# A change to a kernel

A Trainium2 kernel in Tile. Each change is traced through the code before it is run; then its result is given, and at the end why.

## The inputs

From the reference program:

~~~python
D_MODEL = 1024
BATCH = 1
SEQ = 1024
DEPTH = 1
DEC_BATCH = 8
DEC_SEQ = 4
PAST_LEN = 8192
PAGE_SIZE = 128
D_MIX = D_MODEL
D_SSD = D_MIX // 2
SSD_HEAD_DIM = 64
SSD_HEADS = D_SSD // SSD_HEAD_DIM
SSD_GROUPS = 2
SSD_STATE = 128
SSD_CONV_W = 4
SSD_CHUNK = 128
SSD_CONV_DIM = D_SSD + 2 * SSD_GROUPS * SSD_STATE
D_S5 = D_MIX - D_SSD
S5_CH = 16
S5_GROUPS = D_S5 // S5_CH
S5_STATE = 64
S5_DT_MIN = 0.001
S5_DT_MAX = 0.1
SSD_DT_MIN = 0.001
SSD_DT_MAX = 0.1
D_FF = -(-8 * D_MODEL // (3 * 256)) * 256
IN_PROJ = D_SSD + SSD_CONV_DIM + SSD_HEADS + D_S5
N_ADA = 6
EPS = 1e-6
kernel_name = "hymba_ssd_s5_adaln_decode_step"
~~~

The reference program's inputs, by name, type and shape:

~~~text
x_prompt: float32 [1, 1024, 1024]
x_sample: float32 [8, 4, 1024]
c_prompt: float32 [1, 1024]
c_sample: float32 [8, 1024]
state_ssd: float32 [1, 8, 8, 64, 128]
state_conv: float32 [1, 8, 3, 1024]
state_s5_re: float32 [1, 8, 32, 64]
state_s5_im: float32 [1, 8, 32, 64]
w_ada: float32 [1, 1024, 6144]
b_ada: float32 [1, 6144]
norm1_g: float32 [1, 1024]
w_in: float32 [1, 1024, 2056]
conv_w: float32 [1, 4, 1024]
conv_b: float32 [1, 1024]
ssd_dt_bias: float32 [1, 8]
ssd_A_log: float32 [1, 8]
ssd_D: float32 [1, 8]
ssd_norm_g: float32 [1, 512]
s5_A_re: float32 [1, 32, 64]
s5_A_im: float32 [1, 32, 64]
s5_log_step: float32 [1, 32]
s5_B_re: float32 [1, 32, 64, 16]
s5_B_im: float32 [1, 32, 64, 16]
s5_C_re: float32 [1, 32, 16, 64]
s5_C_im: float32 [1, 32, 16, 64]
s5_D: float32 [1, 512]
w_glu: float32 [1, 512, 512]
b_glu: float32 [1, 512]
w_out: float32 [1, 1024, 1024]
norm2_g: float32 [1, 1024]
w_ffn_gate: float32 [1, 1024, 2816]
w_ffn_up: float32 [1, 1024, 2816]
w_ffn_down: float32 [1, 2816, 1024]
w_ada_f: float32 [1024, 2048]
b_ada_f: float32 [2048]
normf_g: float32 [1024]
~~~

## The kernel

This version passes the check below. Parts that the changes do not touch are left out, as marked.

~~~python
import numpy as np
import concourse.bass as bass
from concourse import mybir
F32 = mybir.dt.float32
F32R = mybir.dt.float32r
I32 = mybir.dt.int32
AF = mybir.ActivationFunctionType
ALU = mybir.AluOpType
PSUM = bass.MemoryType.PSUM
DRAM = bass.MemoryType.DRAM
BL = ((0, 384), (384, 384), (768, 288))
NF = 22
GROUPS = (4, 4, 4, 4, 3, 3)
CST = {}
_o = 0
for _n, _w in (("ident", 128), ("mle", 128), ("sel", 9), ("smq", 2), ("msle", 32), ("msgt", 32),
               ("mgt", 128), ("dmask", 16), ("same", 8), ("scmask", 64)):
    CST[_n] = (_o, _w)
    _o += _w
    if _n == "msgt":
        CST1 = _o
CSTW = _o
PAR = {}
_o = 0
for _n, _w in (("b_ada", 64), ("gs", 64), ("conv_w", 32), ("conv_b", 8), ("D", 4), ("norm_g", 4), ("b_glu", 4),
               ("s5_D", 4), ("dt_bias", 8), ("A_log", 8), ("cT", 72),
               ("h0re", 128), ("h0im", 128), ("cs", 192)):
    PAR[_n] = (_o, _w)
    _o += _w
    if _n == "A_log":
        PAR1 = _o
PARW = _o
EXP_C = [1.0 / 5040, 1.0 / 720, 1.0 / 120, 1.0 / 24, 1.0 / 6, 0.5, 1.0]
MAGIC = 12582912.0
MAN = {mybir.EngineType.PE}
MAN0 = {mybir.EngineType.PE, mybir.EngineType.DVE, mybir.EngineType.Activation, mybir.EngineType.Pool}
def build(tc, nc, A, O):
    V, S, G, T, SY = nc.vector, nc.scalar, nc.gpsimd, nc.tensor, nc.sync
    mult, add, sub = ALU.mult, ALU.add, ALU.subtract
    uid = [0]
    def nm(p):
        uid[0] += 1
        return f"{p}_{uid[0]}"
    stack = []
    def pool(name, side="left", **k):
        p = tc.tile_pool(name=name, bufs=k.pop("bufs", 1), side=side, **k)
        h = p.__enter__()
        stack.append((name, p))
        return h
    def close(name):
        for i in range(len(stack) - 1, -1, -1):
            if stack[i][0] == name:
                stack.pop(i)[1].__exit__(None, None, None)
                return
    cp = pool("const")
    st = pool("stream")
    ub = pool("ub")
    s5c = pool("s5c", side="right")
    pap = pool("psa", space=PSUM)
    phase = {}
    def psum_phase(n, mm, ps):
        if phase:
            close("ps" + phase["n"])
        phase.update(n=n, mm=mm, ps=ps, pool=pool("ps" + n, space=PSUM))
# ... lines 65 to 67 left out
    def store(o, i):
        return S.dma_start(o, i)
    def dma(o, i):
        if anchor[0] is None:
            return SY.dma_start(o, i)
        with tc.issue_after(anchor[0].ins):
            return SY.dma_start(o, i)
    def tl(p, shape, tag, dt=F32, bufs=1):
        return p.tile(shape, dt, tag=tag, name=nm(tag), bufs=bufs)
    def ps(shape=(128, 512)):
        return phase["pool"].tile(list(shape), F32, tag="ps", name=nm("ps"), bufs=phase["ps"])
    def psm():
        return phase["pool"].tile([128, 512], F32, tag="mm", name=nm("mm"), bufs=phase["mm"])
    def tt(e, o, a, b, op):
        e.tensor_tensor(o, a, b, op)
    def ts(o, a, s1, s2=None, o0=mult, o1=add, e=None):
        if s2 is None:
            (e or V).tensor_scalar(o, a, s1, None, o0)
        else:
            (e or V).tensor_scalar(o, a, s1, s2, o0, o1)
    def stt(o, a, s, b, o0, o1):
        V.scalar_tensor_tensor(o, a, s, b, o0, o1)
    def act(o, a, f, bias=0.0, scale=1.0):
        S.activation(o, a, f, bias=bias, scale=scale)
    def mm(o, l, r, start=True, stop=True):
        T.matmul(o, l, r, start=start, stop=stop)
    cst = tl(cp, [128, CST1], "cst")
# ... lines 95 to 97 left out
    C = {n: cst[:, o:o + w] if o < CST1 else cst2[:, o - CST1:o - CST1 + w] for n, (o, w) in CST.items()}
    P = {n: par[:, o:o + w] if o < PAR1 else par2[:, o - PAR1:o - PAR1 + w] for n, (o, w) in PAR.items()}
    ones = tl(cp, [128, 128], "ones")
# ... lines 101 to 104 left out
    mod = tl(cp, [128, 64, 9], "mod")
    def raw_tile():
        return tl(st, [128, 2048], "raw", bufs=2)
    def split_w(raw, lo_eng):
        out = []
        for h in range(2):
            hi = tl(st, [128, 1024], "wh", F32R, bufs=2)
            lo = tl(st, [128, 1024], "wl", F32R, bufs=2)
            r = raw[:, 1024 * h:1024 * h + 1024]
            act(hi, r, AF.Copy)
            tt(lo_eng[h] if type(lo_eng) is tuple else lo_eng, lo, r, hi.bitcast(F32), sub)
            out.append((hi, lo))
        return out
    def pair(src, lo_eng=G):
        raw = raw_tile()
        dma(raw, src)
        return split_w(raw, lo_eng)
    def group(o, wk, rk):
        n = len(wk)
        for s in range(3):
            for k in range(n):
                w = wk[k][1 if s == 2 else 0]
                r = rk[k][1 if s == 1 else 0]
                mm(o, w, r, start=(s == 0 and k == 0), stop=(s == 2 and k == n - 1))
    def ada_load(m0, n, p, tag, bufs):
        raw = tl(p, [128, 1024 * n], tag, bufs=bufs).rearrange("p (k c) -> p k c", k=8)
        ld = dma(raw, A["w_ada"][m0 // 2].rearrange("p (k c) -> p k c", c=256)[:, :, 128 * (m0 % 2):128 * (m0 % 2 + n)])
        return raw, ld
    def ada_mm(raw, n, pt="pa"):
        pa = pap.tile([128, 512], F32, tag=pt, name=nm("pa"), bufs=1)
        for kk in range(2):
            for j in range(4):
                mm(pa[32 * j:32 * j + 32, 0:128 * n], cs[:, 2 * j + kk, :], raw[:, 2 * j + kk, :],
                   start=(kk == 0), stop=(kk == 1))
        sb = tl(cp, [128, 256], "adasb", bufs=2)
        act(sb[:, 0:128 * n], pa[:, 0:128 * n], AF.Copy)
        return pa, sb
    def ada_fin(m0, n, pa, sb):
        for h in range(n):
            mm(pa[:, 256 + 16 * h:265 + 16 * h], sb[:, 128 * h:128 * h + 128], C["sel"])
        o = pa[:, 256:256 + 16 * n].rearrange("p (h r) -> p h r", r=16)[:, :, 0:9]
        d = mod[:, m0:m0 + n, :]
        sh = [128, n, 9]
        if n == 1:
            ts(d, o, c1[:, m0:m0 + 1], P["gs"][:, m0:m0 + 1], add, mult)
        else:
            tt(V, d, o, c1[:, m0:m0 + n].unsqueeze(2).to_broadcast(sh), add)
            tt(V, d, d, P["gs"][:, m0:m0 + n].unsqueeze(2).to_broadcast(sh), mult)
    def ada(m0, n, p, tag, bufs, pt="pa"):
        raw, ld = ada_load(m0, n, p, tag, bufs)
        ada_fin(m0, n, *ada_mm(raw, n, pt))
        return ld
    ada_next = [16]
    def ada_more(n):
        for _ in range(n):
            if ada_next[0] < 64:
                ada(ada_next[0], 1, st, "arw", 1)
                ada_next[0] += 1
    ada_raw = [None]
    ada_open = [None]
    def ada_a():
        m = ada_next[0]
        if ada_raw[0] is not None:
            ada_open[0] = (m, 1) + ada_mm(ada_raw[0], 1)
            m = ada_next[0] = m + 1
        ada_raw[0] = ada_load(m, 1, st, "arw", 1)[0] if m < 64 else None
    def ada_b():
        ada_fin(*ada_open[0])
    def rsqrt(o, ssq, n, scale):
        ms = tl(cp, [128, 9], "rq_m", bufs=2)[:, 0:n]
        t = tl(cp, [128, 9], "rq_t", bufs=2)[:, 0:n]
        it = tl(cp, [128, 9], "rq_i", I32, bufs=2)[:, 0:n]
        ts(ms, ssq, scale, 1e-6, mult, add)
        V.tensor_scalar(it, ms.bitcast(I32), 1, None, ALU.logical_shift_right)
        V.tensor_scalar(it, it, -1, 0x5F3759DF, mult, add)
        y = it.bitcast(F32)
        for r in range(3):
            stt(t, y, -0.5, y, mult, mult)
            tt(V, t, t, ms, mult)
            stt(o if r == 2 else y, t, 1.5, y, add, mult)
    def nbt(pt="nb"):
        return pap.tile([128, 512], F32, tag=pt, name=nm("nb"), bufs=1)
    def rstd_bcast(accs, w, pt):
        p1 = nbt(pt)
        n = -(-w // 128)
        for c in range(n):
            for i, acc in enumerate(accs):
                mm(p1[:, 384 + 2 * c:385 + 2 * c], acc[:, 128 * c:128 * c + 128], ones[:, 0:1],
                   start=(i == 0), stop=(i == len(accs) - 1))
        rs = tl(cp, [128, 3], "rs", bufs=2)[:, 0:n]
        rsqrt(rs, p1[:, 384:384 + 2 * n].rearrange("p (c z) -> p c z", z=2)[:, :, 0], n, 1.0 / 1024)
        for c in range(n):
            mm(p1[:, 128 * c:128 * c + 128], rs[:, c:c + 1].to_broadcast([128, 128]), ident)
        return p1
    def norm_mod(b, k, d, x, rstd, ia, ib, w):
        wp = w if b < 2 else 256
        stt(d[:, 0:wp], x[:, 0:wp], mod[:, ia + k, 0:1], rstd[:, 0:wp], mult, mult)
        if b == 2:
            a = mod[:, ia + k, 1:9].unsqueeze(2).to_broadcast([128, 8, 4])
            bb = mod[:, ib + k, 1:9].unsqueeze(2).to_broadcast([128, 8, 4])
            dv = d[:, 256:288].rearrange("p (b l) -> p b l", l=4)
            tt(V, d[:, 256:288], x[:, 256:288], rstd[:, 256:288], mult)
            tt(V, dv, dv, a, mult)
            tt(V, dv, dv, bb, add)
    def bias_hl(b, k, d, ib, hi, lo, w, full, e):
        wp = w if b < 2 else 256
        bs = mod[:, ib + k, 0:1]
        if full:
            act(d[:, 0:wp], d[:, 0:wp], AF.Identity, bias=bs)
            act(hi, d, AF.Copy)
            tt(e, lo, d, hi.bitcast(F32), sub)
        else:
            act(hi, d, AF.Identity, bias=bs)
            stt(lo, d, bs, hi.bitcast(F32), add, sub)
    def sq_acc(acc, src, w, first, e, p=None, bufs=2):
        if first:
            if w % 128:
                V.memset(acc[:, w:384], 0.0)
            act(acc[:, 0:w], src, AF.Square)
        else:
            sq = tl(p or cp, [128, 384], "sq", bufs=bufs)
            act(sq[:, 0:w], src, AF.Square)
            tt(e, acc[:, 0:w], acc[:, 0:w], sq[:, 0:w], add)
    def ub_tiles(b):
        w = BL[b][1]
        return (tl(ub, [128, 8, w], f"uh{b}", F32R), tl(ub, [128, 8, w], f"ul{b}", F32R))
    xp = pool("xp")
    wdt = tl(xp, [128, 8, 32], "wdt")
    xTv = A["xT"].rearrange("k p t -> p k t")
    XB = []
    AR = []
    def ada_ld(k):
        raw = tl(xp, [128, 2048], "araw", bufs=3).rearrange("p (k c) -> p k c", k=8)
        for h in range(2):
            m = k + 8 * h
            ld = dma(raw[:, :, 128 * h:128 * h + 128],
                     A["w_ada"][m // 2].rearrange("p (k c) -> p k c", c=256)[:, :, 128 * (m % 2):128 * (m % 2) + 128])
        AR.append(raw)
        return ld
    def x_ld(b):
        c0, w = BL[b]
        xb = tl(xp, [128, 8, w], f"xb{b}")
        for h in range(4):
            dma(xb[:, 2 * h:2 * h + 2, :], xTv[:, 2 * h:2 * h + 2, c0:c0 + w])
        XB.append(xb)
    x_ld(0)
    dma(par, A["par"][:, 0:PAR1])
# ... lines 252 to 266 left out
    def ada_do(k, fin):
        if fin:
            pa, sb = ast[k]
            for h in range(2):
                mm(pa[:, 256 + 16 * h:265 + 16 * h], sb[:, 128 * h:128 * h + 128], C["sel"])
            o = pa[:, 256:288].rearrange("p (h r) -> p h r", r=16)[:, :, 0:9]
            d, c, g = mod[:, k:k + 9:8, :], c1[:, k:k + 9:8], P["gs"][:, k:k + 9:8]
            sh = [128, 2, 9]
            tt(V, d, o, c.unsqueeze(2).to_broadcast(sh), add)
            tt(V, d, d, g.unsqueeze(2).to_broadcast(sh), mult)
        else:
            ast[k] = ada_mm(AR[k], 2)
    def prep_a(b, k):
        c0, w = BL[b]
        xk = XB[b][:, k, :]
        tt(G if b == 2 else V, xk, xk, RB[b], mult)
    def prep_m(b, k):
        xk = XB[b][:, k, :]
        wp = BL[b][1] if b < 2 else 256
        ak, bk = mod[:, 8 + k, :], mod[:, k, :]
        if b == 1:
            act(xk, xk, AF.Identity, bias=bk[:, 0:1], scale=ak[:, 0:1])
        else:
            ts(xk[:, 0:wp], xk[:, 0:wp], ak[:, 0:1], bk[:, 0:1])
        if b == 2:
            dv = xk[:, 256:288].rearrange("p (b l) -> p b l", l=4)
            for v, op in ((ak, mult), (bk, add)):
                tt(V, dv, dv, v[:, 1:9].unsqueeze(2).to_broadcast([128, 8, 4]), op)
    def prep_h(b, k):
        act(U[b][0][:, k, :], XB[b][:, k, :], AF.Copy)
    def prep_l(b, k):
        tt(V if b == 1 else G, U[b][1][:, k, :], XB[b][:, k, :], U[b][0][:, k, :].bitcast(F32), sub)
    og = {}
    def u_mm(b, k):
        w = BL[b][1]
        for hh, p in ((0, 0), (0, 2), (1, 0), (1, 2), (0, 1), (1, 1)):
            mm(og[hh, b][:, 0:w], W0[hh][1 if p == 2 else 0][:, 128 * k:128 * k + 128],
               U[b][1 if p == 1 else 0][:, k, :], start=(k == 0 and p == 0), stop=(k == 7 and p == 1))
    def dt_mm(b, k):
        for j in range(3):
            n = 32 if b == 2 and j == 2 else 128
            mm(pd[32 * j:32 * j + 32, 128 * b:128 * b + n], wdt[:, k, :], XB[b][:, k, 128 * j:128 * j + n],
               start=(k == 0 and b == 0), stop=(k == 7 and b == 2))
    sacc = {}
    def stat_sq(b, k0, k1):
        c0, w = BL[b]
        if k0 == 0:
            sacc[b] = [tl(xp, [128, 384], "acc", bufs=4) for e in range(2)]
        for k in range(k0, k1):
            e = (0, 1, 0, 1, 0, 1, 0, 0)[k]
            sq_acc(sacc[b][e], XB[b][:, k, :], w, k < 2, (V, G)[e], xp, 4)
        if k1 == 8:
            tt(V, sacc[b][0], sacc[b][0], sacc[b][1], add)
    def stat_mm(b):
        for c in range(3):
            mm(PQ[2][:, 384 + 6 * b + 2 * c:385 + 6 * b + 2 * c], sacc[b][0][:, 128 * c:128 * c + 128], ones[:, 0:1])
    def stat_r(b, n):
        rs = tl(cp, [128, 9], "rs", bufs=2)[:, 0:3 * n]
        rsqrt(rs, PQ[2][:, 384 + 6 * b:384 + 6 * b + 6 * n].rearrange("p (c z) -> p c z", z=2)[:, :, 0], 3 * n, 1.0 / 1024)
        return rs
    def stat_b(b, rs):
        w = BL[b][1]
        for c in range(3):
            mm(PQ[b][:, 128 * c:128 * c + 128], rs[:, c:c + 1].to_broadcast([128, 128]), ident)
        xk = XB[b][:, 0, :]
        tt(V, xk, xk, PQ[b][:, 0:w], mult)
        rb = tl(xp, [128, w], f"rb{b}")
        act(rb, PQ[b][:, 0:w], AF.Copy)
        RB.append(rb)
        og[1, b] = ps()
    RB = []
    U = [ub_tiles(b) for b in range(3)]
    dtraw = tl(cp, [128, 9, 8], "dtraw")
    with tc.manual_schedule(engines=MAN0):
        V.memset(cs, 0.0)
        act(cs, cs, AF.Silu)
        PQ = [ps() for b in range(3)]
        for b in range(3):
            og[0, b] = psm()
        pd = nbt()
        for b in range(2):
            stat_sq(b, 0, 8)
            stat_mm(b)
        tt(V, c1, P["b_ada"], C["scmask"], add)
        act(cs[:, :, 0:9], P["cT"].rearrange("p (k r) -> p k r", r=9), AF.Silu)
        rs = stat_r(0, 2)
        W0 = split_w(raw0, (V, G))
        ada_do(0, False)
        stat_b(0, rs[:, 0:3])
        ada_do(0, True)
        prep_m(0, 0)
        prep_h(0, 0)
        stat_b(1, rs[:, 3:6])
        prep_m(1, 0)
        prep_h(1, 0)
        prep_l(0, 0)
        prep_l(1, 0)
        prep_a(0, 1)
        prep_a(1, 1)
        u_mm(0, 0)
        stat_sq(2, 0, 2)
        ada_do(1, False)
        u_mm(1, 0)
        stat_sq(2, 2, 8)
        ada_do(1, True)
        dt_mm(0, 0)
        dt_mm(1, 0)
        prep_m(1, 1)
        prep_h(1, 1)
        prep_m(0, 1)
        ada_do(2, False)
        prep_h(0, 1)
        prep_l(1, 1)
        prep_l(0, 1)
        prep_a(0, 2)
        prep_a(1, 2)
        stat_mm(2)
        ada_do(2, True)
        rs = stat_r(2, 1)
        for k in range(1, 11):
            n, m = k + 1, k - 3
            if k < 8:
                u_mm(0, k)
            if n < 8:
                prep_m(1, n)
                prep_h(1, n)
                prep_m(0, n)
            if k < 6:
                ada_do(k + 2, False)
            if k < 8:
                u_mm(1, k)
            if k == 1:
                stat_b(2, rs)
            if 0 <= m + 1 < 8:
                prep_m(2, m + 1)
# ... lines 402 to 416 left out
            if k < 6:
                ada_do(k + 2, True)
            if m >= 0:
                u_mm(2, m)
                dt_mm(2, m)
    og = [og[hh, b] for hh in range(2) for b in range(3)]
    pt = nbt("pa")
    for b in range(3):
        nj = 3 if b < 2 else 2
        ds = tl(cp, [128, 384], "sq", bufs=2)[:, 0:128]
        V.memset(ds, 0.0)
        act(ds[0:32 * nj, :], pd[0:32 * nj, 128 * b:128 * b + 128], AF.Copy)
        if b == 2:
            V.tensor_copy(ds[64:96, :].rearrange("p (j t) -> p j t", j=4),
                          pd[64:96, 256:288].unsqueeze(1).to_broadcast([32, 4, 32]))
        T.transpose(pt[:, 128 * b:128 * b + 128], ds, ident)
    for b in range(3):
        V.tensor_copy(dtraw[:, 3 * b:3 * b + 3, :],
                      pt[:, 128 * b:128 * b + 96].rearrange("p (j r) -> p j r", r=32)[:, :, 0:8])
    close("xp")
    dt = tl(cp, [128, 9, 8], "dt")
    dA = tl(cp, [128, 9, 8], "dA")
    dec = tl(cp, [128, 9, 8], "dec")
    eAt = tl(cp, [128, 64], "eAt")
    eAs = tl(cp, [128, 64], "eAs")
    tmp = tl(st, [128, 1024], "arw")
    xq, e1, z1, z2 = (tmp[:, 72 * i:72 * i + 72].rearrange("p (c h) -> p c h", h=8) for i in range(4))
    def bc9(a):
        return a.unsqueeze(1).to_broadcast([128, 9, 8])
# ... lines 446 to 470 left out
    p1 = nbt("pa")
# ... lines 472 to 483 left out
    def s16(tag):
        return tl(s5c, [128, 16], tag)
# ... lines 486 to 512 left out
    PIC = 3.1415925
# ... lines 514 to 540 left out
    tt(V, fim, ta, tn, mult)
    def cmul(e, ore, oim, ar, ai, br, bi, t1, t2, conj=False):
        tt(e, t1, ar, br, mult)
        tt(e, t2, ai, bi, mult)
        tt(e, ore, t1, t2, add if conj else sub)
        tt(e, t1, ar, bi, mult)
        tt(e, t2, ai, br, mult)
        tt(e, oim, t1, t2, sub if conj else add)
    pt1 = tl(s5c, [128, 4, 16], "pt1")
    pt2 = tl(s5c, [128, 4, 16], "pt2")
    def pwr(lo, hi):
        return pw[:, lo:hi, 0, :], pw[:, lo:hi, 1, :]
    def powmul(lo, n, base):
        a = pwr(lo - base, lo - base + n)
        o = pwr(lo, lo + n)
        sh = [128, n, 16]
        br = pw[:, base, 0, :].unsqueeze(1).to_broadcast(sh)
        bi = pw[:, base, 1, :].unsqueeze(1).to_broadcast(sh)
        cmul(V, o[0], o[1], a[0], a[1], br, bi, pt1[:, 0:n], pt2[:, 0:n])
# ... lines 560 to 570 left out
    def unit(re, im):
        tt(V, ta, re, re, mult)
        tt(V, tb, im, im, mult)
        tt(V, ta, ta, tb, add)
        ts(ta, ta, -0.5, 1.5)
        tt(V, re, re, ta, mult)
        tt(V, im, im, ta, mult)
    def csq(ore, oim, re, im):
        tt(V, ta, re, re, mult)
        tt(V, tb, im, im, mult)
        tt(V, tn, re, im, mult)
        tt(V, ore, ta, tb, sub)
        ts(oim, tn, 2.0)
# ... lines 584 to 605 left out
    u5d = drp.tile([4, 128, 1152], F32, tag="u5d", name="u5d")
    kd = drp.tile([4, 128, 240], F32, tag="kd", name="kd")
    xad = drp.tile([8, 128, 1056], F32, tag="xad", name="xad")
    zd = drp.tile([2, 128, 1056], F32, tag="zd", name="zd")
    ygd = drp.tile([512, 8, 136], F32, tag="ygd", name="ygd")
    def s5_params(q):
# ... lines 612 to 615 left out
        BT = tl(s5, [128, 2, 4, 128], "BT", bufs=2)
# ... lines 617 to 629 left out
        CP = tl(s5, [128, 2, 4, 9, 16], "CP", bufs=2)
# ... lines 631 to 643 left out
        BD = tl(s5, [128, 2, 4, 32], "BD")
# ... lines 645 to 652 left out
        ks = tl(s5, [128, 240], "ks")
# ... lines 654 to 661 left out
        W = tl(s5, [128, 2, 4, 128], "W", bufs=2)
# ... lines 663 to 673 left out
    def s5_run(q, prm):
# ... lines 675 to 698 left out
        H = tl(s5, [128, 2, 4, 137], "H")
# ... lines 700 to 730 left out
    def wk8(w):
        return [(w[0][:, 128 * k:128 * k + 128], w[1][:, 128 * k:128 * k + 128]) for k in range(8)]
    def in_group(w, b):
        o = psm()
        uh, ul = U[b]
        group(o[:, 0:BL[b][1]], wk8(w), [(uh[:, k, :], ul[:, k, :]) for k in range(8)])
        return o
# ... lines 738 to 777 left out
    def z_tile(m, w):
        for b, (c0, wd) in enumerate(BL):
            o = in_group(w, b)
            zs = tl(cp, [128, 384], "sq", bufs=2)
            act(zs[:, 0:wd], o[:, 0:wd], AF.Silu)
            dma(zd[m][:, c0:c0 + wd], zs[:, 0:wd])
        ada_more(2)
# ... lines 785 to 788 left out
    ws = pair(A["w_in"][1], V)
# ... lines 790 to 795 left out
    ws = pair(A["w_in"][2], G)
# ... lines 797 to 807 left out
        ws = pair(A["w_in"][4 + i], G)
# ... lines 809 to 822 left out
    ws = pair(A["w_in"][3], G)
    def z_unit(h, b):
        c0, wd = BL[b]
        o = in_group(ws[h], b)
        act(yT[:, 2 + h, c0:c0 + wd], o[:, 0:wd], AF.Copy)
    ST = {}
    def ct(c, shape, tag, bufs):
        if c == 8:
            return tl(sd, shape, tag + "8")
        return tl(sd, shape, tag, bufs=bufs)
    def ssd_r(c, eng):
# ... lines 834 to 839 left out
        for g in range(2):
            r = []
            for p, d in enumerate((dAh.bitcast(F32), dAl) if c < 8 else (dA,)):
                R = tl(sd, [128, 4, 128], "R", F32R if c < 8 else F32, bufs=4)[0:n, :, 0:n]
# ... lines 844 to 847 left out
    def turn(o, x):
        if o.shape[0] == 128:
            T.transpose(o, x, ident)
        else:
            mm(o, x, ident)
    def ssd_a(c):
# ... lines 854 to 856 left out
        E = []
# ... lines 858 to 948 left out
    def y_gate(c, Ec):
        d = yT[:, :, 128 * c:128 * c + Ec.shape[2]]
        tt(G, d, d, Ec, mult)
    HS = {}
    def smp_load(q):
        for b in range(4 * q, 4 * q + 4):
            HS[b] = tl(sd, [128, 512], "hs", bufs=4)
            dma(HS[b], A["h0T"][b])
    def smp_out(q):
# ... lines 958 to 963 left out
        pos = s["po"] = tl(sd, [128, 512], "pos")
        act(pos, po, AF.Copy)
        for j in range(4):
            h3 = HS[4 * q + j].rearrange("p (h q) -> p h q", q=64)
            b = 4 * q + j
            tt(G, h3, h3, eAs[:, 8 * b:8 * b + 8].unsqueeze(2).to_broadcast([128, 8, 64]), mult)
    def smp_turn(q):
        s = ST[8]
        pt = ps()
        for m in range(4):
            T.transpose(pt[:, 128 * m:128 * m + 128], s["po"][:, 128 * m:128 * m + 128], ident)
        pv = pt.rearrange("p (m c) -> p m c", m=4)
        ev = s["Ec"][:, :, 16 * q:16 * q + 16].rearrange("p m (j l) -> p m j l", l=4)
        for l in range(4):
            tt(V, ev[:, :, :, l], ev[:, :, :, l], pv[:, :, 16 * q + l:16 * q + l + 109:36], mult)
    def smp_state(q):
# ... lines 980 to 982 left out
        for g in range(2):
            for j in range(4):
                r = slice(32 * j, 32 * j + 32)
                mm(pst[j][:, 256 * g:256 * g + 256], Bm[r, g],
                   s["Xd"][r, 4 * g:4 * g + 4].rearrange("p h q -> p (h q)"))
        for j in range(4):
            hb = HS.pop(4 * q + j)
            tt(V, hb, hb, pst[j], add)
            dma(O["ssds"][4 * q + j], hb)
    MX = [ub_tiles(b) for b in range(3)]
    def natural(gq, b):
        n = 48 if b < 2 else 32
        return gq[:, :, 8 + 48 * b:8 + 48 * b + n].rearrange("p i n -> p n i")
    def glu_load(q):
        GQ[q] = tl(gl, [128, 8, 136], "gq")
        dma(GQ[q], ygd[128 * q:128 * q + 128])
    GQ = {}
    def glu_in(q):
        gq = GQ.pop(q)
        for b in range(3):
            wp = 384 if b < 2 else 256
            mh, ml_ = MX[b]
            parts = [(natural(gq, b), slice(0, wp), 8)]
            if b == 2:
                parts.append((gq[:, 0:4, 0:8].rearrange("p l n -> p n l"), slice(256, 288), 4))
            for src, sl, r in parts:
                hi = mh[:, q, sl].rearrange("p (n r) -> p n r", r=r)
                lo = ml_[:, q, sl].rearrange("p (n r) -> p n r", r=r)
                act(hi, src, AF.Copy)
                tt(G, lo, src, hi.bitcast(F32), sub)
        if q < 3:
            glu_load(q + 1)
    def glu_unit(wg, m, b):
        wv = [(wg[m // 2][0][:, 512 * (m % 2) + 128 * k:512 * (m % 2) + 128 * k + 128],
               wg[m // 2][1][:, 512 * (m % 2) + 128 * k:512 * (m % 2) + 128 * k + 128]) for k in range(4)]
        c0, w = BL[b]
        mh, ml_ = MX[b]
        o = psm()
        group(o[:, 0:w], wv, [(mh[:, k, :], ml_[:, k, :]) for k in range(4)])
        sg = tl(gl, [128, 384], "sg", bufs=2)[:, 0:w]
        act(sg, o[:, 0:w], AF.Sigmoid, bias=P["b_glu"][:, m:m + 1])
        gf = tl(gl, [128, 384], "gf", bufs=2)[:, 0:w]
        tt(V, gf, mh[:, m, :].bitcast(F32), ml_[:, m, :].bitcast(F32), add)
        tt(V, gf, gf, sg, mult)
        act(mh[:, 4 + m, :], gf, AF.Copy)
        tt(G, ml_[:, 4 + m, :], gf, mh[:, 4 + m, :].bitcast(F32), sub)
    GN = {}
    def gn_sq(b):
        c0, w = BL[b]
        GN[b] = []
        for g in range(2):
            acc = tl(gl, [128, 384], "gac", bufs=2)
            for i in range(2):
                sq_acc(acc, yT[:, 2 * g + i, c0:c0 + w], w, i == 0, V)
            GN[b].append(acc)
    def gn_stat(b):
        p1 = nbt()
        for g in range(2):
            for c in range(3):
                i = 6 * g + 2 * c
                mm(p1[:, 384 + i:385 + i], GN[b][g][:, 128 * c:128 * c + 128], ones[:, 0:1])
        rs = tl(gl, [128, 6], "grs", bufs=2)
        rsqrt(rs, p1[:, 384:396].rearrange("p (c z) -> p c z", z=2)[:, :, 0], 6, 1.0 / 256)
        GN[b] = rs
    def gn_out(b, g):
        c0, w = BL[b]
        mh, ml_ = MX[b]
        rs = GN[b]
        pb = nbt()
        for c in range(3):
            mm(pb[:, 128 * c:128 * c + 128], rs[:, 3 * g + c:3 * g + c + 1].to_broadcast([128, 128]), ident)
        for i in range(2):
            m = 2 * g + i
            gf = tl(gl, [128, 384], "gf", bufs=2)[:, 0:w]
            stt(gf, yT[:, m, c0:c0 + w], P["norm_g"][:, m:m + 1], pb[:, 0:w], mult, mult)
            act(mh[:, m, :], gf, AF.Copy)
            tt(G, ml_[:, m, :], gf, mh[:, m, :].bitcast(F32), sub)
    GU = [(m, b) for b in range(3) for m in range(4)]
    def glus(wg, n):
        for _ in range(n):
            glu_unit(wg, *GU.pop(0))
    PG, PV = [G] * 4, [G, V, G, V]
    with tc.manual_schedule(engines=MAN):
        ada_a()
        glu_load(0)
# ... lines 1068 to 1084 left out
        act(yT[:, 2:4, :], yT[:, 2:4, :], AF.Silu)
        y_gate(0, HS.pop("Ec"))
        glu_in(0)
        ada_a()
# ... lines 1089 to 1155 left out
    psum_phase("3", 6, 0)
    x2p = pool("x2", side="right")
    x2 = tl(x2p, [128, 8, 1056], "x2")
    acc2 = [tl(x2p, [128, 384], "acc2", bufs=4) for b in range(3)]
    def residual(o, m, b, ig, c0=None, w=None):
        if c0 is None:
            c0, w = BL[b]
        wp = w if b < 2 else 256
        d = x2[:, m, c0:c0 + wp]
        stt(d, o[:, 0:wp], mod[:, ig + m, 0:1], d, mult, add)
        if b == 2:
            tmp = tl(x2p, [128, 8, 4], "rtmp", bufs=2)
            tt(V, tmp, o[:, 256:288].rearrange("p (b l) -> p b l", l=4),
               mod[:, ig + m, 1:9].unsqueeze(2).to_broadcast([128, 8, 4]), mult)
            ds_ = x2[:, m, 1024:1056].rearrange("p (b l) -> p b l", l=4)
            tt(V, ds_, ds_, tmp, add)
    def out_group(w, m, b):
        c0, wd = BL[b]
        o = psm()
        group(o[:, 0:wd], wk8(w), [(MX[b][0][:, k, :], MX[b][1][:, k, :]) for k in range(8)])
        residual(o, m, b, 16)
        sq_acc(acc2[b], x2[:, m, c0:c0 + wd], wd, m == 0, V)
    hp = pool("hp")
    VV = []
    def norm2(b):
        c0, w = BL[b]
        pb = rstd_bcast([acc2[b]], w, ("nb", "pa")[b % 2])
        vh, vl = ub_tiles(b)
        VV.append((vh, vl))
        for k in range(8):
            if k % 2 == 0:
                t2 = tl(hp, [128, 1056], ("hh", "hl")[k // 2 % 2], F32, bufs=5)
            t = t2[:, 384 * (k % 2):384 * (k % 2) + w]
            norm_mod(b, k, t, x2[:, k, c0:c0 + w], pb, 32, 24, w)
            bias_hl(b, k, t, 24, vh[:, k, :], vl[:, k, :], w, b == 2 or k % 2 == 0, G)
    anchor[0] = xst
    for i in range(4):
        ws = pair(A["w_out"][i])
        for hh in range(2):
            dma(x2[:, 2 * i + hh, :], A["xT"][2 * i + hh])
        for b in range(3):
            for hh in range(2):
                out_group(ws[hh], 2 * i + hh, b)
            if i == 3:
                norm2(b)
    yTv = O["yT"].rearrange("k p t -> p k t")
    def final_norm(i, b, accs, c0, w, nd):
        with tc.high_priority():
            pb = rstd_bcast(accs, w, ("nb", "pa")[i % 2])
        rb = tl(x2p, [128, 384], "rbf")[:, 0:w]
        act(rb, pb[:, 0:w], AF.Copy)
        wp = w if b < 2 else 256
        for k in range(8):
            d = x2[:, k, c0:c0 + w]
            if k % 8 in (1, 4, 6):
                tt(G, d, d, rb, mult)
            else:
                tt(V, d, d, pb[:, 0:w], mult)
            if i == 3 and k % 2:
                ts(d, d, mod[:, 56 + k, 0:1], mod[:, 48 + k, 0:1])
            else:
                act(d[:, 0:wp], d[:, 0:wp], AF.Identity, bias=mod[:, 48 + k, 0:1], scale=mod[:, 56 + k, 0:1])
            if b == 2:
                dv = d[:, 256:288].rearrange("p (b l) -> p b l", l=4)
                for q, op in ((56, mult), (48, add)):
                    tt(V, dv, dv, mod[:, q + k, 1:9].unsqueeze(2).to_broadcast([128, 8, 4]), op)
            if k % nd == nd - 1:
                ks = slice(k + 1 - nd, k + 1)
                dma(yTv[:, ks, c0:c0 + w], x2[:, ks, c0:c0 + w])
    f0 = 0
    for gi, gn in enumerate(GROUPS):
        last = gi == len(GROUPS) - 1
        hts = []
        for f in range(f0, f0 + gn):
            wgt, wup = pair(A["w_gu"][f])
            hh_ = tl(hp, [128, 1056], "hh", F32R, bufs=5)
            hl_ = tl(hp, [128, 1056], "hl", F32R, bufs=5)
            for b, (c0, w) in enumerate(BL):
                rk = [(VV[b][0][:, k, :], VV[b][1][:, k, :]) for k in range(8)]
                og = psm()
                group(og[:, 0:w], wk8(wgt), rk)
                ou = psm()
                group(ou[:, 0:w], wk8(wup), rk)
                sg = tl(hp, [128, 384], "sgt", bufs=2)[:, 0:w]
                act(sg, og[:, 0:w], AF.Silu)
                tt(V, sg, sg, ou[:, 0:w], mult)
                act(hh_[:, c0:c0 + w], sg, AF.Copy)
                tt(V, hl_[:, c0:c0 + w], sg, hh_[:, c0:c0 + w].bitcast(F32), sub)
            hts.append((hh_, hl_))
            ada_more(2 if f < 4 else 1)
        f0 += gn
        if last:
            ws = []
            for i, n in enumerate((2, 1)):
                raw = raw_tile()
                dma(raw[:, 0:1024 * n], A[f"w_dn{gi}"][:, 2048 * i:2048 * i + 1024 * n])
                for hh in range(n):
                    if i == 0:
                        hi = tl(hp, [128, 1056], "hh", F32R, bufs=5)[:, 0:1024]
                        lo = tl(hp, [128, 1056], "hl", F32R, bufs=5)[:, 0:1024]
                    else:
                        hi = tl(st, [128, 1024], "wh", F32R, bufs=2)
                        lo = tl(st, [128, 1024], "wl", F32R, bufs=2)
                    r = raw[:, 1024 * hh:1024 * hh + 1024]
                    act(hi, r, AF.Copy)
                    tt(G, lo, r, hi.bitcast(F32), sub)
                    ws.append((hi, lo))
            for i, (b, c0, w) in enumerate(((2, 768, 288), (0, 0, 384), (1, 384, 256), (1, 640, 128))):
                accs = [tl(x2p, [128, 384], "acc2", bufs=4) for _ in range(2)]
                for m in range(8):
                    wv = []
                    for k in range(gn):
                        q, o_ = divmod(128 * (gn * m + k), 1024)
                        wv.append((ws[q][0][:, o_:o_ + 128], ws[q][1][:, o_:o_ + 128]))
                    o = psm()
                    group(o[:, 0:w], wv, [(x[0][:, c0:c0 + w], x[1][:, c0:c0 + w]) for x in hts])
                    with tc.high_priority():
                        residual(o, m, b, 40, c0, w)
                        sq_acc(accs[m % 2], x2[:, m, c0:c0 + w], w, m < 2, V if m % 2 else G)
                final_norm(i, b, accs, c0, w, 1 if i < 3 else 4)
            break
        for i in range(4):
            raw = raw_tile()
            dma(raw[:, 0:256 * gn], A[f"w_dn{gi}"][i])
            hi = tl(st, [128, 1024], "wh", F32R, bufs=2)
            lo = tl(st, [128, 1024], "wl", F32R, bufs=2)
            act(hi[:, 0:256 * gn], raw[:, 0:256 * gn], AF.Copy)
            tt(G, lo[:, 0:256 * gn], raw[:, 0:256 * gn], hi[:, 0:256 * gn].bitcast(F32), sub)
            for hh in range(2):
                m = 2 * i + hh
                off = 128 * gn * hh
                wv = [(hi[:, off + 128 * k:off + 128 * k + 128], lo[:, off + 128 * k:off + 128 * k + 128])
                      for k in range(gn)]
                for b, (c0, w) in enumerate(BL):
                    o = psm()
                    group(o[:, 0:w], wv, [(x[0][:, c0:c0 + w], x[1][:, c0:c0 + w]) for x in hts])
                    residual(o, m, b, 40)
    for n, p in reversed(stack):
        p.__exit__(None, None, None)
OUTS = dict(yT=(8, 128, 1056), ssdp=(128, 512), ssds=(8, 128, 512), convp=(128, 8, 3), convs=(128, 8, 8, 3),
            s5p=(128, 2, 16), s5s=(128, 2, 16, 8))
def pack(I):
    f = np.float32
    I = {k: np.asarray(v) for k, v in I.items()}
    A = {}
# ... lines 1301 to 1304 left out
    def tiles(w, kt):
        n = w.shape[1] // 128
        t = w.reshape(kt, 128, n, 128).transpose(2, 1, 0, 3).reshape(n, 128, kt * 128)
        return t
    def pairs(t):
        n = t.shape[0] // 2
        return t.reshape(n, 2, 128, t.shape[2]).transpose(0, 2, 1, 3).reshape(n, 128, -1)
# ... lines 1312 to 1322 left out
    f0 = 0
    for gi, gn in enumerate(GROUPS):
        t = tiles(dn[128 * f0:128 * (f0 + gn)], gn)
        A[f"w_dn{gi}"] = pairs(t) if gi < len(GROUPS) - 1 else t.transpose(1, 0, 2).reshape(128, -1)
        f0 += gn
    A["h0T"] = I["state_ssd"][0].transpose(0, 3, 1, 2).reshape(8, 128, 512)
    def gp(a):
        r = a.shape[2:]
        a = a.reshape(16, 2, 64, *r)
        return np.moveaxis(a, 0, 2).reshape(128, 16, *r)
# ... lines 1333 to 1336 left out
    def col(v):
        return v.reshape(-1, 128).T
    gs = np.ones((128, 64), f)
    gs[:, 8:16] = col(I["norm1_g"][0])
    gs[:, 32:40] = col(I["norm2_g"][0])
    gs[:, 56:64] = col(I["normf_g"])
    c9 = np.concatenate([I["c_prompt"], I["c_sample"]], 0)
    p = dict(
# ... lines 1345 to 1347 left out
        D=np.repeat(I["ssd_D"][0].reshape(4, 2), 64, 1).T,
# ... lines 1349 to 1358 left out
    def put(n, v):
        o, w = CST[n]
        c[0:v.shape[0], o:o + w] = v
# ... lines 1362 to 1386 left out
    def ungp(a):
        r = a.shape[2:]
        return np.moveaxis(a.reshape(2, 64, 16, *r), 2, 0).reshape(32, 64, *r)
# ... lines 1390 to 1394 left out
def kernel(**inputs):
    import concourse.bacc as _bacc
    import concourse.tile as _tile
    from concourse.bass_utils import run_bass_kernel_spmd as _run
    arrays = pack(inputs)
    nc = _bacc.Bacc("TRN2", target_bir_lowering=False, num_devices=1)
    A = {n: nc.dram_tensor(n, a.shape, F32, kind="ExternalInput").ap() for n, a in arrays.items()}
    O = {n: nc.dram_tensor(n, s, F32, kind="ExternalOutput").ap() for n, s in OUTS.items()}
    with _tile.TileContext(nc, schedule_with_timeline_sim=True) as tc:
        build(tc, nc, A, O)
    r = _run(nc, [arrays], core_ids=[0])
    return unpack(r.results[0])
~~~

## The check

Each version is built for the chip and then run in the instruction-level simulator with its race detector on. The run must end, and the outputs must be finite and agree with the reference within bounds. A version can fail by a data race, a semaphore race, a deadlock, NaN or inf, wrong values, a read of memory that it has not written, or a refusal by the build. The simulator fills memory that was never written with NaN and refuses most reads of bytes that still belong to an earlier tile. Tile gives a tile its slot at its first write; tiles of one tag take their slots in the order in which the code first writes them, while other ready work may be reordered; a deadlock over slots is found when the kernel is built.

## Change 1, to the kernel above

~~~diff
--- before.py
+++ after.py
@@ -170,21 +170,25 @@
         ada_raw[0] = ada_load(m, 1, st, "arw", 1)[0] if m < 64 else None
     def ada_b():
         ada_fin(*ada_open[0])
-    def rsqrt(o, ssq, n, scale):
+    def rsqrt(o, ssq, n, scale, table=False):
         ms = tl(cp, [128, 9], "rq_m", bufs=2)[:, 0:n]
         t = tl(cp, [128, 9], "rq_t", bufs=2)[:, 0:n]
         it = tl(cp, [128, 9], "rq_i", I32, bufs=2)[:, 0:n]
         ts(ms, ssq, scale, 1e-6, mult, add)
-        V.tensor_scalar(it, ms.bitcast(I32), 1, None, ALU.logical_shift_right)
-        V.tensor_scalar(it, it, -1, 0x5F3759DF, mult, add)
         y = it.bitcast(F32)
-        for r in range(3):
+        if table:
+            act(t, ms, AF.Sqrt)
+            V.reciprocal(y, t)
+        else:
+            V.tensor_scalar(it, ms.bitcast(I32), 1, None, ALU.logical_shift_right)
+            V.tensor_scalar(it, it, -1, 0x5F3759DF, mult, add)
+        for r in (2,) if table else range(3):
             stt(t, y, -0.5, y, mult, mult)
             tt(V, t, t, ms, mult)
             stt(o if r == 2 else y, t, 1.5, y, add, mult)
     def nbt(pt="nb"):
         return pap.tile([128, 512], F32, tag=pt, name=nm("nb"), bufs=1)
-    def rstd_bcast(accs, w, pt):
+    def rstd(accs, w, pt, table=False):
         p1 = nbt(pt)
         n = -(-w // 128)
         for c in range(n):
@@ -192,10 +196,14 @@
                 mm(p1[:, 384 + 2 * c:385 + 2 * c], acc[:, 128 * c:128 * c + 128], ones[:, 0:1],
                    start=(i == 0), stop=(i == len(accs) - 1))
         rs = tl(cp, [128, 3], "rs", bufs=2)[:, 0:n]
-        rsqrt(rs, p1[:, 384:384 + 2 * n].rearrange("p (c z) -> p c z", z=2)[:, :, 0], n, 1.0 / 1024)
+        rsqrt(rs, p1[:, 384:384 + 2 * n].rearrange("p (c z) -> p c z", z=2)[:, :, 0], n, 1.0 / 1024, table)
+        return p1, rs, n
+    def spread(p1, rs, n):
         for c in range(n):
             mm(p1[:, 128 * c:128 * c + 128], rs[:, c:c + 1].to_broadcast([128, 128]), ident)
         return p1
+    def rstd_bcast(accs, w, pt):
+        return spread(*rstd(accs, w, pt))
     def norm_mod(b, k, d, x, rstd, ia, ib, w):
         wp = w if b < 2 else 256
         stt(d[:, 0:wp], x[:, 0:wp], mod[:, ia + k, 0:1], rstd[:, 0:wp], mult, mult)
@@ -334,6 +342,9 @@
         act(rb, PQ[b][:, 0:w], AF.Copy)
         RB.append(rb)
         og[1, b] = ps()
+    def warm(n):
+        for _ in range(n):
+            mm(og[0, 2][:, 0:128], ones, ones)
     RB = []
     U = [ub_tiles(b) for b in range(3)]
     dtraw = tl(cp, [128, 9, 8], "dtraw")
@@ -347,6 +358,8 @@
         for b in range(2):
             stat_sq(b, 0, 8)
             stat_mm(b)
+            if b == 0:
+                warm(12)
         tt(V, c1, P["b_ada"], C["scmask"], add)
         act(cs[:, :, 0:9], P["cT"].rearrange("p (k r) -> p k r", r=9), AF.Silu)
         rs = stat_r(0, 2)
@@ -371,6 +384,7 @@
         ada_do(1, True)
         dt_mm(0, 0)
         dt_mm(1, 0)
+        warm(4)
         prep_m(1, 1)
         prep_h(1, 1)
         prep_m(0, 1)
@@ -1012,6 +1026,8 @@
                 tt(G, lo, src, hi.bitcast(F32), sub)
         if q < 3:
             glu_load(q + 1)
+    bg2 = tl(cp, [128, 4], "bg2")
+    ts(bg2, P["b_glu"], 0.5)
     def glu_unit(wg, m, b):
         wv = [(wg[m // 2][0][:, 512 * (m % 2) + 128 * k:512 * (m % 2) + 128 * k + 128],
                wg[m // 2][1][:, 512 * (m % 2) + 128 * k:512 * (m % 2) + 128 * k + 128]) for k in range(4)]
@@ -1020,7 +1036,8 @@
         o = psm()
         group(o[:, 0:w], wv, [(mh[:, k, :], ml_[:, k, :]) for k in range(4)])
         sg = tl(gl, [128, 384], "sg", bufs=2)[:, 0:w]
-        act(sg, o[:, 0:w], AF.Sigmoid, bias=P["b_glu"][:, m:m + 1])
+        act(sg, o[:, 0:w], AF.Tanh, bias=bg2[:, m:m + 1], scale=0.5)
+        act(sg, sg, AF.Copy, 0.5, 0.5)
         gf = tl(gl, [128, 384], "gf", bufs=2)[:, 0:w]
         tt(V, gf, mh[:, m, :].bitcast(F32), ml_[:, m, :].bitcast(F32), add)
         tt(V, gf, gf, sg, mult)
@@ -1199,29 +1216,26 @@
             if i == 3:
                 norm2(b)
     yTv = O["yT"].rearrange("k p t -> p k t")
-    def final_norm(i, b, accs, c0, w, nd):
-        with tc.high_priority():
-            pb = rstd_bcast(accs, w, ("nb", "pa")[i % 2])
-        rb = tl(x2p, [128, 384], "rbf")[:, 0:w]
-        act(rb, pb[:, 0:w], AF.Copy)
+    def final_mul(k, pb, rb, c0, w, on_g):
+        d = x2[:, k, c0:c0 + w]
+        if on_g:
+            tt(G, d, d, rb, mult)
+        else:
+            tt(V, d, d, pb[:, 0:w], mult)
+    def final_add(b, k, c0, w, on_v, nd):
         wp = w if b < 2 else 256
-        for k in range(8):
-            d = x2[:, k, c0:c0 + w]
-            if k % 8 in (1, 4, 6):
-                tt(G, d, d, rb, mult)
-            else:
-                tt(V, d, d, pb[:, 0:w], mult)
-            if i == 3 and k % 2:
-                ts(d, d, mod[:, 56 + k, 0:1], mod[:, 48 + k, 0:1])
-            else:
-                act(d[:, 0:wp], d[:, 0:wp], AF.Identity, bias=mod[:, 48 + k, 0:1], scale=mod[:, 56 + k, 0:1])
-            if b == 2:
-                dv = d[:, 256:288].rearrange("p (b l) -> p b l", l=4)
-                for q, op in ((56, mult), (48, add)):
-                    tt(V, dv, dv, mod[:, q + k, 1:9].unsqueeze(2).to_broadcast([128, 8, 4]), op)
-            if k % nd == nd - 1:
-                ks = slice(k + 1 - nd, k + 1)
-                dma(yTv[:, ks, c0:c0 + w], x2[:, ks, c0:c0 + w])
+        d = x2[:, k, c0:c0 + w]
+        if on_v:
+            ts(d[:, 0:wp], d[:, 0:wp], mod[:, 56 + k, 0:1], mod[:, 48 + k, 0:1])
+        else:
+            act(d[:, 0:wp], d[:, 0:wp], AF.Identity, bias=mod[:, 48 + k, 0:1], scale=mod[:, 56 + k, 0:1])
+        if b == 2:
+            dv = d[:, 256:288].rearrange("p (b l) -> p b l", l=4)
+            for q, op in ((56, mult), (48, add)):
+                tt(V, dv, dv, mod[:, q + k, 1:9].unsqueeze(2).to_broadcast([128, 8, 4]), op)
+        if k % nd == nd - 1:
+            ks = slice(k + 1 - nd, k + 1)
+            dma(yTv[:, ks, c0:c0 + w], x2[:, ks, c0:c0 + w])
     f0 = 0
     for gi, gn in enumerate(GROUPS):
         last = gi == len(GROUPS) - 1
@@ -1245,6 +1259,9 @@
             ada_more(2 if f < 4 else 1)
         f0 += gn
         if last:
+            dm = tl(cp, [128, 1], "dm")
+            act(dm, hts[-1][0][:, 1055:1056].bitcast(F32), AF.Square)
+            act(dm, dm, AF.Sqrt)
             ws = []
             for i, n in enumerate((2, 1)):
                 raw = raw_tile()
@@ -1260,19 +1277,79 @@
                     act(hi, r, AF.Copy)
                     tt(G, lo, r, hi.bitcast(F32), sub)
                     ws.append((hi, lo))
-            for i, (b, c0, w) in enumerate(((2, 768, 288), (0, 0, 384), (1, 384, 256), (1, 640, 128))):
-                accs = [tl(x2p, [128, 384], "acc2", bufs=4) for _ in range(2)]
-                for m in range(8):
-                    wv = []
-                    for k in range(gn):
-                        q, o_ = divmod(128 * (gn * m + k), 1024)
-                        wv.append((ws[q][0][:, o_:o_ + 128], ws[q][1][:, o_:o_ + 128]))
-                    o = psm()
-                    group(o[:, 0:w], wv, [(x[0][:, c0:c0 + w], x[1][:, c0:c0 + w]) for x in hts])
-                    with tc.high_priority():
+            pieces = ((2, 768, 288), (0, 0, 384), (1, 384, 256), (1, 640, 128))
+            on_g = ((1, 4, 6,), (1, 4, 6,), (1, 3, 5, 7,), (1, 4, 6,))
+            on_v = ((), (), (2, 6,), (1, 3, 5, 7,))
+            pend, nrm = None, {}
+            def norm_a():
+                i, accs, w = pend
+                nrm[i] = rstd(accs, w, ("nb", "pa")[i % 2], True)
+            def norm_b():
+                i, accs, w = pend
+                pb = spread(*nrm[i])
+                rb = tl(x2p, [128, 384], "rbf")[:, 0:w]
+                act(rb, pb[:, 0:w], AF.Copy)
+                nrm[i] = pb, rb
+            def norm_m(k):
+                i, accs, w = pend
+                final_mul(k, *nrm[i], pieces[i][1], w, k in on_g[i])
+            def norm_o(k, mul=True):
+                i, accs, w = pend
+                if mul:
+                    norm_m(k)
+                final_add(*pieces[i][:1], k, *pieces[i][1:], k in on_v[i], (1, 1, 1, 4)[i])
+            with tc.manual_schedule(engines=MAN0):
+                for i, (b, c0, w) in enumerate(pieces):
+                    accs = [tl(x2p, [128, 384], "acc2", bufs=4) for _ in range(2)]
+                    adds = []
+                    hk = ((0, 2, 3), (2, 4, 5), (2, 4, 5), (5, 7, 8))[i]
+                    for m in range(8):
+                        wv = []
+                        for k in range(gn):
+                            q, o_ = divmod(128 * (gn * m + k), 1024)
+                            wv.append((ws[q][0][:, o_:o_ + 128], ws[q][1][:, o_:o_ + 128]))
+                        o = psm()
+                        group(o[:, 0:w], wv, [(x[0][:, c0:c0 + w], x[1][:, c0:c0 + w]) for x in hts])
+                        if pend and m == hk[0]:
+                            norm_a()
+                        if pend and m == hk[1]:
+                            norm_b()
                         residual(o, m, b, 40, c0, w)
-                        sq_acc(accs[m % 2], x2[:, m, c0:c0 + w], w, m < 2, V if m % 2 else G)
-                final_norm(i, b, accs, c0, w, 1 if i < 3 else 4)
+                        xm = x2[:, m, c0:c0 + w]
+                        if m < 2:
+                            if w % 128:
+                                V.memset(accs[m][:, w:384], 0.0)
+                            act(accs[m][:, 0:w], xm, AF.Square)
+                        elif i == 3 and m >= 6:
+                            accs.append(tl(x2p, [128, 128], "acc3", bufs=2))
+                            act(accs[-1][:, 0:w], xm, AF.Square)
+                        else:
+                            sq = tl(cp, [128, 384], "sq", bufs=2)
+                            act(sq[:, 0:w], xm, AF.Square)
+                            adds.append((V if m % 2 else G, accs[m % 2][:, 0:w], sq[:, 0:w]))
+                        while len(adds) > (1 if m < 7 else 0):
+                            e, a, q = adds.pop(0)
+                            tt(e, a, a, q, add)
+                        if pend:
+                            for k in range(8):
+                                if ((0, 0, 1, 2, 3, 3, 4, 5), (0, 0, 1, 2, 3, 3, 4, 5), (0, 0, 1, 2, 3, 3, 4, 5), (0, 0, 0, 0, 1, 1, 1, 1))[i][k] + hk[2] == m:
+                                    norm_o(k)
+                    if i == 3:
+                        for k in range(8):
+                            norm_m(k)
+                        for k in (0, 1, 2, 3, 4, 5, 6, 7)[:2]:
+                            norm_o(k, False)
+                        old, pend = pend, (i, accs, w)
+                        norm_a()
+                        pend = old
+                        for k in (0, 1, 2, 3, 4, 5, 6, 7)[2:]:
+                            norm_o(k, False)
+                    pend = (i, accs, w)
+                norm_b()
+                for k in range(8):
+                    norm_m(k)
+                for k in (0, 1, 2, 3, 4, 5, 6, 7):
+                    norm_o(k, False)
             break
         for i in range(4):
             raw = raw_tile()
~~~

### Trace

1. The hunks in the diff's order.
 - `rsqrt` gains `table`: a ScalarE `Sqrt` into `t`, a VectorE reciprocal into `it` viewed as F32, then one Newton pass.
 - `rstd_bcast` is split into `rstd` (stat matmuls, rsqrt) and `spread`.
 - `warm(n)`: fp32 matmuls of `ones` by `ones` into `og[0, 2][:, 0:128]`, called with 12 and with 4.
 - `bg2`, [128, 4] in `cp`, holds half of `b_glu`. The sigmoid becomes Tanh followed by Copy.
 - `final_norm` is split into `final_mul` and `final_add`.
 - `dm`, [128, 1] in `cp`, takes a Square and a Sqrt.
 - The last group's loop runs under `manual_schedule(engines=MAN0)`, with each piece's normalisation spread over the next piece's `m` trips. New tag `acc3` in `x2p`, two slots of [128, 128].

2. `rsqrt`. Is `y` read before it is written? With `table`, `act(t, ms, AF.Sqrt)` writes `t`, and `V.reciprocal(y, t)` is the first write of `it`. The loop runs once with r = 2: t = -0.5·y·y, t = t·ms, o = (t + 1.5)·y. That is one Newton step, written to `o`. The input `ms` is a mean square plus 1e-6, so it is positive. Without `table`, the two integer instructions still precede the first use of `y`, and `y = it.bitcast(F32)` emits nothing. Both paths hold.

3. `warm`. Can it spoil the sums in `og[0, 2]`? The first real write there is `u_mm(2, 0)`, at loop trip k = 3 (m = k - 3), with `start=(k == 0 and p == 0)`, hence start true. Both `warm` calls are earlier on the PE in a manually ordered section. The Trainium skill's PSUM page says a `first_mm` matmul clears the bits of the bank over the written quadrants and overwrites. It also says PSUM writes land in issue order. The warm values (128 everywhere in columns 0 to 127) therefore disappear, and that bank has no other user. The early first write of `og[0, 2]` takes its "mm" slot before `og[0, 0]`. The phase's slot count is in a left-out line, but three "mm" tiles were already live together. The lines that fill `ones` are left out; `stat_mm(0)` reads the same tile just before.

4. Glu. sigmoid(x + b) = 0.5·tanh(0.5x + 0.5b) + 0.5. The code gives Tanh `scale=0.5` and `bias=bg2[:, m:m + 1]`, and then `act(sg, sg, AF.Copy, 0.5, 0.5)` passes bias 0.5 and scale 0.5. The algebra agrees. `ts(bg2, P["b_glu"], 0.5)` reads the part of `par` loaded by `dma(par, A["par"][:, 0:PAR1])`, since `b_glu` precedes `A_log`. `dm` reads column 1055 of the last `hh_`, written by the b = 2 copy over 768 to 1055; its square is nonnegative, so Sqrt is finite.

5. Slots in the new loop. "sq" has two: at m = 2 tile a is written, at m = 3 tile b is written and a's add is issued, and at m = 4 the new tile takes a's slot after that add. "acc2" has four: piece i takes two while piece i-1's two await `norm_a` inside piece i; piece i-2's were read in piece i-1. Does the PE order form a cycle? `norm_a` follows group(m) and needs only adds issued at m = 7 of the previous piece; six "mm" slots are freed by earlier `residual` calls. Tags alternate nb, pa, nb, pa, and each earlier tile's reads are issued before its successor. No cycle appears.

6. Operands and widths. `final_mul` on GpSimd reads `rb` in SBUF, and VectorE reads `pb` in PSUM as its single PSUM input. For w = 288 the accumulators' columns 288 to 383 are cleared by `V.memset(accs[m][:, w:384], 0.0)`. For piece 3, w = 128 and n = 1, so `acc3` tiles are read only in columns 0 to 127, all written. Growth in SBUF is about 1 KiB, and the total cannot be formed from the printed lines.

7. Does every k of every piece reach its output DMA? The only calls inside the `m` loop come from `(...)[i][k] + hk[2] == m`, with m from 0 to 7.
 - i = 0: `pend` is None, so nothing is called.
 - i = 1 (pend is piece 0): `hk` = (2, 4, 5). The offsets (0, 0, 1, 2, 3, 3, 4, 5) plus 5 give 5, 5, 6, 7, 8, 8, 9, 10 for k = 0 to 7. At m = 5, k = 0 and 1 run; at m = 6, k = 2; at m = 7, k = 3. No trip equals 8, 9 or 10, so k = 4, 5, 6, 7 match nothing.
 - i = 2 (pend is piece 1): the same `hk` and the same offsets, so k = 4 to 7 are missed again.
 - i = 3 (pend is piece 2): `hk[2]` = 8, so no k matches in the loop.

8. Is there a drain that catches the leftovers? After the `m` loop, `if i == 3:` runs `norm_m(k)` for all eight k and `norm_o(k, False)` for all eight, but `pend` is then piece 2. The tail after the loop serves piece 3, with all eight k. For i = 1 and i = 2, the line after the `m` loop is `pend = (i, accs, w)`, which replaces piece 0 and then piece 1 with four k outstanding. No later line uses `pieces[0]` or `pieces[1]` for normalisation.

9. What the missing calls leave behind. The sole store to `yTv` is in `final_add`: `dma(yTv[:, ks, c0:c0 + w], x2[:, ks, c0:c0 + w])`. For pieces 0 and 1, nd = 1, so each call stores just its own k. Hence `yT[4:8]` is never written in columns 768 to 1055 (piece 0) or 0 to 383 (piece 1). The old `final_norm` looped `for k in range(8)` for every piece, so its removal took those stores away. `x2` still holds finite residual sums there, but they do not leave SBUF. Could an unseen line write `yT`? The store is made through `yTv`, defined next to this code, and no left-out part lies after it within `build`.

10. The kind of failure. No engine reads the missing elements; the loss is in an ExternalOutput. Never-written memory holds NaN under the check's simulator, so the returned `yT` has NaN in half its rows over 672 of 1056 columns. If output buffers were instead preset to something finite, the same hole would be wrong values.

11. Weighing. Steps 2 to 6 found no race, cycle or illegal operand in the printed lines. Steps 7 to 9 give a fault that is certain on every schedule, since it comes from Python loop bounds. The forecast is that the build and run finish and the output check meets NaN in `yT`, with finite wrong values the lesser possibility.

Verdict before the run: it produces NaN or inf (chance of passing: 3 in 100).

### Result

The version produced NaN or inf.

~~~text
output 0 (1, 1024, 1024): relative error nan (under 2e-2 is asked for); farthest at (0, 0, 512): nan for -20.073036193847656; 327680 of 1048576 elements are not finite
output 1 (8, 4, 1024): relative error nan (under 2e-2 is asked for); farthest at (0, 0, 512): nan for 3.3559510707855225; 16384 of 32768 elements are not finite
output 2 (1, 1, 8, 64, 128): relative error 7.717e-06 (under 2e-2 is asked for); farthest at (0, 0, 7, 63, 60): 0.3615929186344147 for 0.3615857660770416
output 3 (1, 8, 8, 64, 128): relative error 2.285e-06 (under 2e-2 is asked for); farthest at (0, 7, 7, 15, 25): 5.189908504486084 for 5.189924240112305
output 4 (1, 1, 3, 1024): relative error 4.546e-07 (under 2e-2 is asked for); farthest at (0, 0, 2, 811): -0.7900406122207642 for -0.7900387048721313
output 5 (1, 8, 3, 1024): relative error 4.933e-07 (under 2e-2 is asked for); farthest at (0, 3, 1, 685): 3.1793160438537598 for 3.179311990737915
output 6 (1, 1, 32, 64): relative error 6.741e-07 (under 2e-2 is asked for); farthest at (0, 0, 6, 1): 0.06354134529829025 for 0.06354141235351562
output 7 (1, 8, 32, 64): relative error 3.084e-07 (under 2e-2 is asked for); farthest at (0, 3, 30, 51): -0.08408994227647781 for -0.08409010618925095
output 8 (1, 1, 32, 64): relative error 6.251e-07 (under 2e-2 is asked for); farthest at (0, 0, 19, 3): -0.03883408010005951 for -0.03883412480354309
output 9 (1, 8, 32, 64): relative error 3.024e-07 (under 2e-2 is asked for); farthest at (0, 5, 21, 48): 0.06839275360107422 for 0.06839287281036377
~~~

## Trying a fix

Step 7 found this fault. Output 0's 327680 non-finite elements are 512 rows by 640 columns; output 1's 16384 are 512 by 32. The repair must issue k = 4 to 7 for pieces 0 and 1 before `pend` changes, without duplicating piece 2's drain.

~~~diff
--- before.py
+++ after.py
@@ -1333,5 +1333,5 @@
                         if pend:
                             for k in range(8):
-                                if ((0, 0, 1, 2, 3, 3, 4, 5), (0, 0, 1, 2, 3, 3, 4, 5), (0, 0, 1, 2, 3, 3, 4, 5), (0, 0, 0, 0, 1, 1, 1, 1))[i][k] + hk[2] == m:
+                                if i < 3 and min(7, ((0, 0, 1, 2, 3, 3, 4, 5), (0, 0, 1, 2, 3, 3, 4, 5), (0, 0, 1, 2, 3, 3, 4, 5), (0, 0, 0, 0, 1, 1, 1, 1))[i][k] + hk[2]) == m:
                                     norm_o(k)
                     if i == 3:
~~~

The trips for i = 1 and 2 become 5, 5, 6, 7, 7, 7, 7, 7, so each k runs exactly once while `nrm` and `pend` still name its piece. The guard leaves i = 3 to its existing drain, which would otherwise multiply piece 2 twice. No tile is added, and `rbf` and the nb/pa tiles are replaced only later in code order. A wrong value or race in the newly issued operations is the small remaining risk. Chance of passing: 91 in 100.

The patched version passed the check.

The pass confirms that with every k of pieces 0 and 1 issued, `yT` is finite and within bounds; the patched version was not run on a chip. The patch cures the fault. It gives up some of the intended spread: k = 4 to 7 gather in trip m = 7 for i = 1 and 2. A drain of only the outstanding k after the `m` loop for i = 1 and 2, before `pend = (i, accs, w)`, would issue each missing call once too; it was not run.

## Why change 1 failed

The deciding rule comes from the code: work held in a pending record must be issued in full before the record is lost for good, and an output element that no DMA stores stays unwritten. Replacing the record for a while is safe if it is restored, as `old, pend = pend, (i, accs, w)` and `pend = old` do for piece 2. The passing kernel was protected by `for k in range(8)` in `final_norm`, run for every piece. The check's NaN fill makes the hole NaN. On a chip, too, no DMA would store those elements; what they would then hold was not tested.

The trace in hindsight. The forecast was right. Step 7 decided it, with steps 8 and 9 showing that nothing drains the leftovers; these steps hold. Step 10's doubt between NaN and finite wrong values is settled as NaN by the message. Step 3 leaned on left-out lines for `ones`: `stat_mm` reads only `ones[:, 0:1]`, while `warm` reads all 128 columns; the run ended without a refused read. The SBUF total in step 6 could not be formed, and the build accepted it. The trace named no second fault, and the patched version showed none.

To carry over. When a loop over all k is replaced by calls spread over another loop's trips through offset tables, evaluate every offset plus base against the trip range for each piece, and check that a drain runs for each piece with leftovers before its pending record is lost.
